# Four-layer token-mixing and feed-forward trunk for prompt and sample tokens

A Trainium2 kernel in Tile, and a series of changes to it. Each change is traced through the code, then its result is given.

The kernel keeps the residual `x` in two halves, A and B, and runs four layers, each a token mixer (pooling, convolution, gated mixing, short convolution) followed by `ffn`. Each `Load` of weights goes by DMA into a raw tile and is split by ACT and DVE (GpSimd subtracts the last `share` columns) into hi and lo tiles, and `mm` accumulates three matmuls per block in PSUM. `Stream.run` walks a list of steps: `fetch` issues loads and splits ahead of the current one, the step's matmuls follow, and pending generators evacuate the PSUM tiles of earlier steps. Longer vector work such as `pool_half(B)` is queued with `S.job` and advanced after the steps by `background`, as far as their `fill` allows. The trunk is written under `tc.manual_schedule()`, and Tile's semaphores and the slot counts of `ap`, `wp` and `pp` order producers and consumers.

## The inputs

The reference program's inputs, by name, type and shape:

~~~text
x_prompt: float32 [1, 512, 1024]
x_sample: float32 [8, 4, 1024]
state_pool: float32 [1, 8, 15, 1024]
state_conv: float32 [1, 8, 30, 1024]
state_shortconv: float32 [1, 8, 2, 1024]
norm_mix: float32 [4, 1024]
norm_ffn: float32 [4, 1024]
norm_final: float32 [1024]
pool_w: float32 [1, 4, 256, 256]
pool_scale: float32 [1, 1024]
conv_w_in: float32 [1, 1024, 2048]
conv_b_in: float32 [1, 2048]
conv_dw: float32 [1, 31, 1024]
conv_dw_b: float32 [1, 1024]
conv_ln_g: float32 [1, 1024]
conv_ln_b: float32 [1, 1024]
conv_w_out: float32 [1, 1024, 1024]
gm_w_in: float32 [1, 1024, 2048]
gm_ln_g: float32 [1, 1024]
gm_ln_b: float32 [1, 1024]
gm_w_s: float32 [1, 4, 128, 128]
gm_b_s: float32 [1, 4, 128]
gm_w_out: float32 [1, 1024, 1024]
sc_w_in: float32 [1, 1024, 3072]
sc_conv: float32 [1, 3, 1024]
sc_w_out: float32 [1, 1024, 1024]
ffn_w_in: float32 [4, 1024, 5632]
ffn_w_out: float32 [4, 2816, 1024]
~~~

## The kernel

This version passes the check below.

~~~python
from contextlib import ExitStack
import concourse.bass as bass
import concourse.tile as tile
from concourse import mybir
from concourse._compat import with_exitstack
from concourse.masks import make_identity
F32 = mybir.dt.float32
F32R = mybir.dt.float32r
I32 = mybir.dt.int32
AF = mybir.ActivationFunctionType
ALU = mybir.AluOpType
PSUM = bass.MemoryType.PSUM
P = 128
D = 1024
NC = D // P
SEQ = 512
DB, DS = 8, 4
NS = DB * DS
DFF = 2816
NF = DFF // P
HF = NF // 2
DEPTH = 4
EPS = 1e-6
WIN = (2, 4, 8, 16)
PB, CB, SB = 15, 30, 2
CW, SW = 31, 3
CH = 128
NG = 4
HP = SEQ // 2
HW = (HP, HP + NS)
HO = (0, HP)
NT = SEQ + NS
TW = HP + NS
C_MIX = 0
C_FFN = C_MIX + DEPTH * NC
C_FIN = C_FFN + DEPTH * NC
C_PSC = C_FIN + NC
C_CB = C_PSC + NC
C_DW = C_CB + 2 * NC
C_DWB = C_DW + CW * NC
C_LNG = C_DWB + NC
C_LNB = C_LNG + NC
C_SC = C_LNB + NC
N_COL = C_SC + SW * NC
PM = {
    "first": (0, P, P), "same": (512, P, P), "new": (1024, NS, NS),
    "state": (1152, NS, DB * PB), "prev": (1280, 16, P),
}
PM_COLS = 1536
@with_exitstack
def trunk_kernel(
    ctx: ExitStack,
    tc: tile.TileContext,
    xA, xB, xt, xs, g0, pmc, par, st_pool, st_conv, st_sc,
    w_pool, w_cin, w_cout, w_gin, w_gout, w_sin, w_sout, w_fin, w_fout,
    gm_g, gm_b, wsT, wsS, gm_bs,
    o_y, o_pp, o_ps, o_psn, o_cp, o_cs, o_vp, o_vs, o_sp, o_ss,
):
    nc = tc.nc
    A, B = 0, 1
    cp = ctx.enter_context(tc.tile_pool(name="cp", bufs=1))
    ap = ctx.enter_context(tc.tile_pool(name="ap", bufs=NBUF))
    wp = ctx.enter_context(tc.tile_pool(name="wp", bufs=1))
    sp = ctx.enter_context(tc.tile_pool(name="sp", bufs=1))
    pp = ctx.enter_context(tc.tile_pool(name="pp", bufs=8, space=PSUM))
    ctx.enter_context(tc.manual_schedule())
    dve, act, pool = nc.vector, nc.scalar, nc.gpsimd
    def T(name, dt=F32):
        return ap.tile([P, TW], dt, tag="A", name=name)
    def PS(name):
        return pp.tile([P, 512], F32, tag="ps", name=name)
    def b3(v, n=DB):
        return v.rearrange("p (b l) -> p b l", b=n)
    x = [cp.tile([P, NC, HW[h]], F32, tag=f"x{h}", name=f"x{h}") for h in (A, B)]
    colsT = cp.tile([P, N_COL], F32, tag="par", name="colsT")
    cpre = cp.tile([P, NC, CB], F32, tag="cpre", name="cpre")
    ones = cp.tile([P, P], F32, tag="ones", name="ones")
    dve.memset(ones, 1.0)
    def col(i):
        return colsT[:, i : i + 1]
    class Step:
        def __init__(self, loads, mm, evac, flush=False, fill=0.0):
            self.loads, self.mm, self.evac = loads, mm, evac
            self.flush, self.fill = flush, fill
    class Load:
        def __init__(self, src, n, name, share=0):
            self.src, self.n, self.name, self.share = src, n, name, share
            self.raw = self.hi = self.lo = None
        def dma(self):
            self.raw = wp.tile([P, 1024], F32, tag="raw", name=f"raw_{self.name}", bufs=NRAW)[:, : self.n]
            nc.sync.dma_start(self.raw, self.src)
        def high(self):
            self.hi = wp.tile([P, 1024], F32R, tag="hi", name=f"hi_{self.name}", bufs=AHI + 1)[:, : self.n]
            act.copy(self.hi, self.raw)
        def low(self):
            n, k = self.n, self.n - self.share
            raw = self.raw
            self.lo = wp.tile([P, 1024], F32R, tag="lo", name=f"lo_{self.name}", bufs=ALO + 1)[:, :n]
            dve.tensor_sub(self.lo[:, :k], raw[:, :k], self.hi[:, :k].bitcast(F32))
            if self.share:
                pool.tensor_sub(self.lo[:, k:], raw[:, k:], self.hi[:, k:].bitcast(F32))
        def tiles(self):
            for k in range(self.n // P):
                s = slice(k * P, (k + 1) * P)
                yield self.hi[:, s], self.lo[:, s]
    class Stream:
        def __init__(self):
            self.steps, self.loads = [], []
            self.nd = self.nh = self.nl = 0
            self.pending, self.jobs, self.credit = [], [], 0.0
        def add(self, loads, mm, evac, flush=False, fill=0.0):
            for l in loads:
                if l not in self.loads[-6:]:
                    self.loads.append(l)
            self.steps.append(Step(loads, mm, evac, flush, fill))
        def do(self, fn):
            self.steps.append(fn)
        def job(self, gen):
            self.jobs.append(gen)
        def background(self, budget):
            self.credit = min(self.credit + budget, 2 * budget)
            while self.jobs and self.credit > 0:
                try:
                    v = next(self.jobs[0])
                except StopIteration:
                    self.jobs.pop(0)
                    continue
                if v is None:
                    return
                self.credit -= v
        def drain(self):
            while self.jobs:
                for _ in self.jobs.pop(0):
                    pass
        def advance(self):
            self.pending = [g for g in self.pending if next(g, self) is not self]
        def fetch(self, cur):
            end = len(self.loads)
            hi, lo = min(cur + 1 + AHI, end), min(cur + 1 + ALO, end)
            while self.nl < lo or self.nh < hi:
                if self.nl < self.nh and self.nl < lo:
                    self.loads[self.nl].low()
                    self.nl += 1
                    continue
                while self.nd < min(self.nl + NRAW, end):
                    self.loads[self.nd].dma()
                    self.nd += 1
                self.loads[self.nh].high()
                self.nh += 1
            while self.nd < min(self.nl + NRAW, end):
                self.loads[self.nd].dma()
                self.nd += 1
        def run(self):
            cur = -1
            for st in self.steps:
                if not isinstance(st, Step):
                    st()
                    continue
                if st.loads:
                    cur = max(cur, self.loads.index(st.loads[0]))
                self.fetch(cur)
                if st.flush:
                    while self.pending:
                        self.advance()
                ps = st.mm([t for l in st.loads for t in l.tiles()])
                self.advance()
                self.pending.append(st.evac(ps))
                self.background(st.fill)
            while self.pending:
                self.advance()
    S = Stream()
    def mm(wt, acts, halves, name):
        ps = {h: PS(f"ps_{name}_{h}") for h in halves}
        last = len(wt) - 1
        for k, (hi, lo) in enumerate(wt):
            for i, (w, part) in enumerate(((hi, 0), (hi, 1), (lo, 0))):
                for h in halves:
                    nc.tensor.matmul(
                        ps[h][:, : HW[h]],
                        w,
                        acts[h][k][part][:, : HW[h]],
                        start=(k == 0 and i == 0),
                        stop=(k == last and i == 2),
                    )
        return ps
    def rsqrt_(ms, shape_of, mk):
        wi, t = mk("ri"), mk("rt")
        wv, tv = shape_of(wi), shape_of(t)
        dve.tensor_scalar(wv.bitcast(I32), ms.bitcast(I32), 1, None, op0=ALU.logical_shift_right)
        dve.tensor_scalar(wv.bitcast(I32), wv.bitcast(I32), -1, -575186465, op0=ALU.mult, op1=ALU.add)
        for k in (64.0, 16.0, 4.0):
            dve.scalar_tensor_tensor(tv, wv, k, wv, op0=ALU.mult, op1=ALU.mult)
            dve.tensor_mul(tv, tv, ms)
            dve.scalar_tensor_tensor(wv, tv, -3.0, wv, op0=ALU.add, op1=ALU.mult)
        return wi
    def col_rsqrt(acc, h, name):
        w = HW[h]
        ps = PS(f"st_{name}")
        nc.tensor.matmul(ps[:, :w], ones, acc[:, :w], start=True, stop=True)
        ms = T(f"ms_{name}")
        dve.tensor_scalar(ms[:, :w], ps[:, :w], 1.0 / D, EPS, op0=ALU.mult, op1=ALU.add)
        return rsqrt_(ms[:, :w], lambda t: t[:, :w], lambda n: T(f"{n}_{name}"))
    class Norm:
        def __init__(self, gcol, name):
            self.g, self.name = gcol, name
            self.acc = [None, None]
            self.hs = [[None] * NC, [None] * NC]
            self.r = [None, None]
            self.sq = {}
        def square(self, h, c):
            w = HW[h]
            q = self.sq[h, c] = T(f"sq_{self.name}_{h}_{c}")
            act.activation(q[:, :w], x[h][:, c, :], AF.Square)
        def add_square(self, h, c, eng):
            w = HW[h]
            q = self.sq.pop((h, c))
            if c == 0:
                self.acc[h] = q
            else:
                eng.tensor_add(self.acc[h][:, :w], self.acc[h][:, :w], q[:, :w])
        def hi(self, h, c):
            t = T(f"hH_{self.name}_{h}_{c}", F32R)
            act.activation(t[:, : HW[h]], x[h][:, c, :], AF.Identity, scale=col(self.g + c))
            self.hs[h][c] = (t, None)
        def lo(self, h, c):
            w = HW[h]
            hi = self.hs[h][c][0]
            t = T(f"hL_{self.name}_{h}_{c}", F32R)
            dve.scalar_tensor_tensor(
                t[:, :w], x[h][:, c, :], col(self.g + c), hi[:, :w].bitcast(F32),
                op0=ALU.mult, op1=ALU.subtract,
            )
            self.hs[h][c] = (hi, t)
        def finish(self, h):
            if self.r[h] is None:
                self.r[h] = col_rsqrt(self.acc[h], h, f"{self.name}_{h}")
    def feed(n, hcs, eng):
        for h, c in hcs:
            n.hi(h, c)
        for h, c in hcs:
            n.square(h, c)
        yield
        for h, c in hcs:
            n.lo(h, c)
        for h, c in hcs:
            n.add_square(h, c, eng)
    def split(src, w, name):
        hi = T(f"H_{name}", F32R)
        lo = T(f"L_{name}", F32R)
        act.copy(hi[:, :w], src)
        return hi, lo
    def split_lo(parts, src, w, eng):
        hi, lo = parts
        eng.tensor_sub(lo[:, :w], src, hi[:, :w].bitcast(F32))
    def add_x(ps, h, c):
        w = HW[h]
        dve.tensor_add(x[h][:, c, :], ps[:, :w], x[h][:, c, :])
    def cols_of(src, name, share):
        return [Load(src[:, i], 1024, f"{name}_{i}", share) for i in range(2)]
    def ffn(layer, n, nxt, halves=(0, 1), rel=False, fill=(0.0, 0.0), tail=0):
        eng = pool if rel else dve
        hn = "".join(map(str, halves))
        for pi, (j0, j1) in enumerate(((0, HF), (HF, NF))):
            K = j1 - j0
            acts = [[None] * K, [None] * K]
            sil = {}
            def gate_evac(ps, j):
                for h in halves:
                    n.finish(h)
                for h in halves:
                    w = HW[h]
                    t = sil[j, h] = T(f"t_{layer}_{j}_{h}")
                    dve.tensor_mul(t[:, :w], ps[h][:, :w], n.r[h][:, :w])
                    act.activation(t[:, :w], t[:, :w], AF.Silu)
                yield
            def up_evac(ps, j, acts, j0):
                q = {}
                for h in halves:
                    w = HW[h]
                    q[h] = T(f"q_{layer}_{j}_{h}")
                    dve.tensor_mul(q[h][:, :w], ps[h][:, :w], n.r[h][:, :w])
                for h in halves:
                    w = HW[h]
                    t = sil.pop((j, h))
                    eng.tensor_mul(q[h][:, :w], q[h][:, :w], t[:, :w])
                    acts[h][j - j0] = split(q[h][:, :w], w, f"p_{layer}_{j}_{h}")
                yield
                for h in halves:
                    w = HW[h]
                    split_lo(acts[h][j - j0], q[h][:, :w], w, eng)
            for j in range(j0, j1):
                lg, lu = cols_of(w_fin[layer, j], f"fi{layer}_{j}_{hn}", 320 if rel else 0)
                S.add([lg], lambda wt, j=j: mm(wt, n.hs, halves, f"g{layer}_{j}"),
                      lambda ps, j=j: gate_evac(ps, j), flush=(j == j0), fill=fill[0])
                S.add([lu], lambda wt, j=j: mm(wt, n.hs, halves, f"u{layer}_{j}"),
                      lambda ps, j=j, acts=acts, j0=j0: up_evac(ps, j, acts, j0), fill=fill[0])
            def out_evac(ps, m, hs, last):
                for h in hs:
                    add_x(ps[h], h, m)
                if last and layer + 1 < DEPTH:
                    yield from feed(nxt, [(h, m) for h in hs], eng)
                elif last:
                    for h in hs:
                        nxt.square(h, m)
                    yield
                    for h in hs:
                        nxt.add_square(h, m, eng)
                yield
            ks = (j0 + (K + 1) // 2, j1)
            lds = []
            for m in range(NC):
                src = w_fout[layer, m]
                nm = f"fo{layer}_{pi}_{m}_{hn}"
                lds.append([
                    Load(src[:, a * P : b * P], (b - a) * P, f"{nm}_{a}", 192 if rel else 0)
                    for a, b in ((j0, ks[0]), ks)
                ])
            seq = [(m, halves) for m in range(NC)]
            if pi == 1 and tail:
                seq = [(m, halves) for m in range(NC - tail)]
                seq += [(m, (h,)) for h in halves for m in range(NC - tail, NC)]
            for i, (m, hs) in enumerate(seq):
                S.add(lds[m],
                      lambda wt, m=m, hs=hs, acts=acts: mm(wt, acts, hs, f"o{layer}_{pi}_{m}"),
                      lambda ps, m=m, hs=hs, last=(pi == 1): out_evac(ps, m, hs, last),
                      flush=(i == 0), fill=fill[1])
    def out_proj(src, acts, n, name, halves=(0, 1), rel=False, fill=0.0, between=None):
        hn = "".join(map(str, halves))
        eng = pool if rel else dve
        def evac(ps, m):
            for h in halves:
                add_x(ps[h], h, m)
            yield from feed(n, [(h, m) for h in halves], eng)
        for q in range(NC // 2):
            for i, l in enumerate(cols_of(src[q], f"{name}_{q}_{hn}", 320 if rel else 0)):
                m = 2 * q + i
                S.add([l], lambda wt, m=m: mm(wt, acts, halves, f"{name}_{m}"),
                      lambda ps, m=m: evac(ps, m), flush=(m == 0), fill=fill)
                if between:
                    between(m)
    blocks = [(A, 0, P), (A, P, P), (B, 0, P), (B, P, P), (B, HP, NS)]
    consts = cp.tile([P, PM_COLS], F32, tag="consts", name="pm")
    def pm(g, kind):
        o, n, _ = PM[kind]
        return consts[:, o + g * n : o + (g + 1) * n]
    def q4(t):
        return [t[:, 256 * g : 256 * (g + 1)] for g in range(NG)]
    ht = []
    t = wp.tile([P, 1024], F32, tag="hi", name="ht_0", bufs=AHI + 1)
    nc.sync.dma_start(t, xt[0])
    ht.append(q4(t))
    ht.append([T(f"ht_1_{g}") for g in range(NG)])
    for g in range(NG):
        act.dma_start(ht[1][g][:, :256], q4(xt[1])[g])
    gBt = wp.tile([P, 1024], F32, tag="lo", name="gB", bufs=ALO + 1)
    nc.sync.dma_start(gBt, g0.partition_broadcast(P)[:, 0, :])
    gB = q4(gBt)
    act.dma_start(consts, pmc)
    wpool = [Load(w_pool[:, i], 1024, f"pool{i}") for i in range(2)]
    wps = {}
    for l in wpool:
        l.dma()
    nc.sync.dma_start(x[A], xA)
    act.dma_start(colsT, par)
    for b in (2, 3):
        ht.append([T(f"ht_{b}_{g}") for g in range(NG)])
        for g in range(NG):
            act.dma_start(ht[b][g][:, :256], q4(xt[b])[g])
    ht.append([T(f"ht_4_{g}") for g in range(NG)])
    stt = [T(f"stp_{g}") for g in range(NG)]
    for g in range(NG):
        pool.dma_start(ht[4][g][:NS, :256], q4(xs)[g])
        pool.dma_start(stt[g][: DB * PB, :256], q4(st_pool)[g])
    nf0 = Norm(C_FFN, "f0")
    def pool_half(h):
        w = HW[h]
        bl = [b for b in range(5) if blocks[b][0] == h]
        nb = len(bl)
        mv = sp.tile([P, nb, 2], F32, tag=f"pmv{h}", name=f"pmv{h}")
        dve.memset(mv, 1.0)
        for i, b in enumerate(bl):
            n = blocks[b][2]
            st = sp.tile([P, NG, 6], F32, tag=f"pst{b}", name=f"pst{b}")
            for g in range(NG):
                dve.bn_stats(out=st[:n, g, :], in_=ht[b][g][:n, :256])
            dve.bn_aggr(out=mv[:n, i, :], in_=st[:n])
            yield 1.4
        ms = sp.tile([P, nb], F32, tag=f"pms{h}", name=f"pms{h}")
        dve.tensor_mul(ms, mv[:, :, 0], mv[:, :, 0])
        dve.scalar_tensor_tensor(ms, ms, EPS, mv[:, :, 1], op0=ALU.add, op1=ALU.add)
        rs = rsqrt_(ms, lambda t: t, lambda n: sp.tile([P, nb], F32, tag=f"p{n}{h}", name=f"p{n}{h}"))
        yield 2.5
        for g in range(NG):
            for i, b in enumerate(bl):
                n = blocks[b][2]
                v = ht[b][g][:n, :256]
                dve.scalar_tensor_tensor(
                    v, v, rs[:n, i : i + 1], gB[g][:n, :256], op0=ALU.mult, op1=ALU.mult
                )
                gs = slice(256 * g, 256 * (g + 1))
                if b == 3:
                    nc.sync.dma_start(o_pp[:, gs], v[P - PB :])
                if b == 4:
                    nc.sync.dma_start(o_psn[:, gs], v)
            yield 1.0
        dact = [None] * NC
        def means(c):
            g = c // 2
            pd = PS(f"pd_{h}_{c}")
            mms = []
            for b in bl:
                _, o, n = blocks[b]
                if n == P:
                    mms.append((ht[b], P, o, P, pm(g, "first" if b == 0 else "same"), True))
                    if b > 0:
                        mms.append((ht[b - 1], P, o, 16, pm(g, "prev"), False))
                else:
                    mms.append((ht[b], NS, o, NS, pm(g, "new")[:NS], True))
                    mms.append((stt, DB * PB, o, NS, pm(g, "state")[: DB * PB], False))
            for i, (t, k, o, n, rhs, start) in enumerate(mms):
                nc.tensor.matmul(
                    pd[:, o : o + n], t[g][:k, (c % 2) * P : (c % 2 + 1) * P], rhs,
                    start=start, stop=(i + 1 == len(mms) or mms[i + 1][5]),
                )
            return pd
        def dsplit(c, pd):
            dact[c] = split(pd[:, :w], w, f"d_{h}_{c}")
            split_lo(dact[c], pd[:, :w], w, dve)
        def project(c):
            g = c // 2
            s = slice((c % 2) * P, (c % 2 + 1) * P)
            wt = [[t[:, s] for t in wps[g, k]] for k in range(2)]
            return mm(wt, {h: dact[2 * g : 2 * g + 2]}, (h,), f"pw_{c}")[h]
        def residual(c, ps):
            dve.scalar_tensor_tensor(
                x[h][:, c, :], ps[:, :w], col(C_PSC + c), x[h][:, c, :], op0=ALU.mult, op1=ALU.add
            )
            return feed(nf0, [(h, c)], pool)
        pend = []
        for c in range(0, NC, 2):
            pds = [means(c), means(c + 1)]
            yield None
            for i in range(2):
                dsplit(c + i, pds[i])
                yield 0.5
        if h == A:
            for g in range(NG):
                for k in range(2):
                    v = wpool[g // 2].raw[:, (g % 2) * 512 + k * 256 : (g % 2) * 512 + (k + 1) * 256]
                    wps[g, k] = split(v, 256, f"wp_{g}_{k}")
                    split_lo(wps[g, k], v, 256, dve)
        prev = None
        for c in range(0, NC, 2):
            pss = [project(c), project(c + 1)]
            yield None
            fs = [residual(c, pss[0]), residual(c + 1, pss[1])]
            for f in fs:
                next(f)
            yield 0.8
            for f in fs:
                next(f, None)
            yield 0.8
    S.do(lambda: [None for _ in pool_half(A)])
    def load_b():
        act.dma_start(x[B], xB)
        act.dma_start(o_ps, st_pool.rearrange("(b l) d -> b l d", b=DB)[:, DS:, :])
        S.job(pool_half(B))
    S.do(load_b)
    n1 = Norm(C_MIX + NC, "n1")
    ffn(0, nf0, n1, (A,), fill=FILL0)
    S.do(S.drain)
    ext = [[None] * NC, [None] * NC]
    cv = [[None] * NC, [None] * NC]
    accm = [None, None]
    cact = [[None] * NC, [None] * NC]
    LS = CB + DS
    def conv_in(h, fill):
        w = HW[h]
        sig, exts = {}, {}
        def gate_evac(ps, c):
            n1.finish(h)
            t = sig[c] = T(f"ct_{h}_{c}")
            dve.tensor_mul(t[:, :w], ps[h][:, :w], n1.r[h][:, :w])
            act.activation(t[:, :w], t[:, :w], AF.Sigmoid, bias=col(C_CB + NC + c))
            yield
        def a_mm(wt, c):
            e = ext[h][c] = T(f"ce_{h}_{c}")
            if h == A:
                pool.memset(e[:, :CB], 0.0)
            else:
                pool.tensor_copy(e[:, :CB], cpre[:, c, :])
                es = exts[c] = T(f"cs_{c}")
                nc.sync.dma_start(es[:, : DB * LS], st_conv[c])
            return mm(wt, n1.hs, (h,), f"ca_{c}")
        def a_evac(ps, c):
            e = ext[h][c]
            q = T(f"cq_{h}_{c}")
            t = sig.pop(c)
            dve.tensor_mul(q[:, :w], ps[h][:, :w], n1.r[h][:, :w])
            ba = col(C_CB + c)
            ev = None
            if h == B:
                ev = b3(exts[c][:, : DB * LS])
                dve.scalar_tensor_tensor(
                    ev[:, :, CB:], b3(q[:, HP:w]), ba, b3(t[:, HP:w]), op0=ALU.add, op1=ALU.mult
                )
            dve.scalar_tensor_tensor(
                e[:, CB : CB + HP], q[:, :HP], ba, t[:, :HP], op0=ALU.add, op1=ALU.mult
            )
            if h == A:
                pool.tensor_copy(cpre[:, c, :], e[:, HP : HP + CB])
            else:
                nc.sync.dma_start(o_cp[:, c, :], e[:, HP : HP + CB])
                nc.sync.dma_start(o_cs[:, c], ev[:, :, DS:])
            S.job(conv_taps(h, c, e, ev))
            if c == NC - 1:
                S.job(conv_norm(h))
            yield
        for c in range(NC):
            la, lg = cols_of(w_cin[c], f"ci{c}_{h}", 320)
            S.add([lg], lambda wt, c=c: mm(wt, n1.hs, (h,), f"cg_{c}"),
                  lambda ps, c=c: gate_evac(ps, c), flush=(c == 0), fill=fill)
            S.add([la], lambda wt, c=c: a_mm(wt, c), lambda ps, c=c: a_evac(ps, c), fill=fill)
    def conv_taps(h, c, e, ev):
        w = HW[h]
        cc = cv[h][c] = T(f"cc_{h}_{c}")
        c2 = T(f"c2_{h}_{c}")
        outs = (cc[:, :HP], c2[:, :HP])
        prs = []
        if ev is not None:
            for t in range(DS):
                pr = T(f"cw_{c}_{t}")
                pv = b3(pr[:, : DB * CW])
                taps = colsT[:, C_DW + c : C_DW + CW * NC : NC].unsqueeze(1).to_broadcast([P, DB, CW])
                pool.tensor_mul(pv, ev[:, :, t : t + CW], taps)
                prs.append(pv)
        for k in range(CW):
            o = outs[k % 2]
            wk = col(C_DW + k * NC + c)
            src = e[:, k : k + HP]
            if k == 0:
                dve.tensor_scalar(o, src, wk, col(C_DWB + c), op0=ALU.mult, op1=ALU.add)
            elif k == 1:
                dve.tensor_scalar(o, src, wk, None, op0=ALU.mult)
            else:
                dve.scalar_tensor_tensor(o, src, wk, o, op0=ALU.mult, op1=ALU.add)
            if k % 2:
                yield 0.8
        if ev is not None:
            for t, pv in enumerate(prs):
                so = b3(cc[:, HP:w])[:, :, t : t + 1]
                dve.tensor_reduce(so, pv, axis=mybir.AxisListType.X, op=ALU.add)
            pool.tensor_scalar(cc[:, HP:w], cc[:, HP:w], col(C_DWB + c), None, op0=ALU.add)
            yield 1.2
        dve.tensor_add(outs[0], outs[0], outs[1])
        if c == 0:
            accm[h] = T(f"cm_{h}")
            act.copy(accm[h][:, :w], cc[:, :w])
        else:
            pool.tensor_add(accm[h][:, :w], accm[h][:, :w], cc[:, :w])
        yield 0.7
    def conv_norm(h):
        w = HW[h]
        yield None
        pm_ = PS(f"cmean_{h}")
        nc.tensor.matmul(pm_[:, :w], ones, accm[h][:, :w], start=True, stop=True)
        yield None
        mu = T(f"cmu_{h}")
        dve.tensor_scalar(mu[:, :w], pm_[:, :w], 1.0 / D, None, op0=ALU.mult)
        av = T(f"cva_{h}")
        sq = []
        for c in range(NC):
            cc = cv[h][c][:, :w]
            dve.tensor_sub(cc, cc, mu[:, :w])
            s = av if c == 0 else T(f"csq_{h}_{c}")
            act.activation(s[:, :w], cc, AF.Square)
            if c:
                pool.tensor_add(av[:, :w], av[:, :w], s[:, :w])
            yield 0.4
        yield None
        yield None
        rs = col_rsqrt(av, h, f"cln_{h}")
        yield 5.0
        for c in range(NC):
            cc = cv[h][c][:, :w]
            dve.tensor_mul(cc, cc, rs[:, :w])
            act.activation(cc, cc, AF.Silu, bias=col(C_LNB + c), scale=col(C_LNG + c))
            cact[h][c] = split(cc, w, f"cn_{h}_{c}")
            yield 0.4
            if c:
                split_lo(cact[h][c - 1], cv[h][c - 1][:, :w], w, dve)
                yield 0.4
        split_lo(cact[h][NC - 1], cv[h][NC - 1][:, :w], w, dve)
    nf1 = Norm(C_FFN + NC, "f1")
    n2 = Norm(C_MIX + 2 * NC, "n2")
    conv_in(A, FILLZ)
    ffn(0, nf0, n1, (B,), rel=True, fill=FILLR)
    S.do(S.drain)
    conv_in(B, FILLZ)
    out_proj(w_cout, cact, nf1, "co", (A,), rel=True, fill=FILLZ)
    ffn(1, nf1, n2, (A,), rel=True, fill=FILLR)
    S.do(S.drain)
    out_proj(w_cout, cact, nf1, "co", (B,))
    ffn(1, nf1, n2, (B,))
    gk = {}
    def gm_consts():
        k = cp.tile([P, PM_COLS], F32, tag="consts", name="gk")
        ws = k[:, :512].rearrange("p (g t) -> p g t", g=NG)
        bs = k[:, 512:1024].rearrange("p (g t) -> p g t", g=NG)
        wss = k[:NS, 1024:1152].rearrange("p (g t) -> p g t", g=NG)
        ident = k[:, 1152:1280]
        make_identity(nc, ident)
        nc.sync.dma_start(ws, wsT)
        nc.sync.dma_start(wss, wsS)
        nc.sync.dma_start(bs, gm_bs.partition_broadcast(P))
        for g in range(NG):
            for w_, n in ((ws, CH), (wss, NS)):
                pool.affine_select(
                    out=w_[:, g, :], in_=w_[:, g, :], pattern=[[1, n]],
                    compare_op=ALU.is_ge, fill=0.0, base=0, channel_multiplier=-1,
                )
        gk.update(ws=ws, bs=bs, wss=wss, ident=ident)
        for nm, src in (("g", gm_g), ("b", gm_b)):
            gk["ln" + nm] = []
            for g in range(NG):
                t = T(f"ln{nm}{g}")
                nc.sync.dma_start(t[:, :256], q4(src)[g].partition_broadcast(P)[:, 0, :])
                gk["ln" + nm].append(t)
    S.do(gm_consts)
    vT = [[None] * NG for _ in blocks]
    bst = [sp.tile([P, NG, 6], F32, tag=f"bst{b}", name=f"bst{b}") for b in range(5)]
    uu = [[None] * NC, [None] * NC]
    vf = [[None] * NC, [None] * NC]
    gact = [[None] * NC, [None] * NC]
    def gm_evac(ps, m):
        for h in (A, B):
            n2.finish(h)
        for h in (A, B):
            w = HW[h]
            t = T(f"gt_{m}_{h}")
            dve.tensor_mul(t[:, :w], ps[h][:, :w], n2.r[h][:, :w])
            act.activation(t[:, :w], t[:, :w], AF.Gelu_apprx_tanh)
            if m < NC:
                vf[h][m] = t
            else:
                uu[h][m - NC] = t
        yield
        if m < NC and m % 2:
            q = m // 2
            pts = {}
            for bb in ((0, 1), (2, 3), (4,)):
                pt = PS(f"vt_{q}_{bb[0]}")
                for j, b in enumerate(bb):
                    h, o, n = blocks[b]
                    pts[b] = pt[:n, j * 256 : (j + 1) * 256]
                    for i in range(2):
                        nc.tensor.transpose(
                            pts[b][:, i * P : (i + 1) * P], vf[h][2 * q + i][:, o : o + n], gk["ident"]
                        )
            yield
            for b, (h, o, n) in enumerate(blocks):
                v = vT[b][q] = T(f"vT_{b}_{q}")
                act.copy(v[:n, :256], pts[b])
            for b, (h, o, n) in enumerate(blocks):
                dve.bn_stats(out=bst[b][:n, q, :], in_=vT[b][q][:n, :256])
            if q == NG - 1:
                S.job(gm_norm())
    def gm_norm():
        mv = sp.tile([P, 5, 2], F32, tag="mv", name="mv")
        dve.memset(mv, 1.0)
        for b, (h, o, n) in enumerate(blocks):
            dve.bn_aggr(out=mv[:n, b, :], in_=bst[b][:n])
        ms = sp.tile([P, 5], F32, tag="gms", name="gms")
        dve.tensor_scalar(ms, mv[:, :, 1], EPS, None, op0=ALU.add)
        rs = rsqrt_(ms, lambda t: t, lambda n: sp.tile([P, 5], F32, tag=f"g{n}", name=f"g{n}"))
        yield 3.0
        for g in range(NG):
            for b, (h, o, n) in enumerate(blocks):
                v = vT[b][g][:n, :256]
                dve.tensor_scalar(
                    v, v, mv[:n, b, 0:1], rs[:n, b : b + 1], op0=ALU.subtract, op1=ALU.mult
                )
            yield 1.5
            for b, (h, o, n) in enumerate(blocks):
                v = vT[b][g][:n, :256]
                (pool if b in (0, 2) else dve).tensor_mul(v, v, gk["lng"][g][:n, :256])
            yield 1.1
            for b, (h, o, n) in enumerate(blocks):
                v = vT[b][g][:n, :256]
                (pool if b in (0, 2) else dve).tensor_add(v, v, gk["lnb"][g][:n, :256])
                if b == 3:
                    nc.sync.dma_start(o_vp[:, g * 256 : (g + 1) * 256], v)
                if b == 4:
                    nc.sync.dma_start(o_vs[:, g * 256 : (g + 1) * 256], v)
            yield 1.1
    def mix_mm(c, h):
        g = c // 2
        pmx = PS(f"mix_{c}_{h}")
        for b, (hb, o, n) in enumerate(blocks):
            if hb == h:
                nc.tensor.matmul(
                    pmx[:, o : o + n], vT[b][g][:n, (c % 2) * P : (c % 2 + 1) * P],
                    gk["ws"][:, g, :] if n == P else gk["wss"][:, g, :], start=True, stop=True,
                )
        return pmx
    def mix_evac(pmx, c, h):
        g = c // 2
        w = HW[h]
        y = T(f"gy_{c}_{h}")
        bs = gk["bs"]
        dve.tensor_add(
            b3(y[:, :HP], 2), b3(pmx[:, :HP], 2), bs[:, g : g + 1, :].to_broadcast([P, 2, CH])
        )
        if h == B:
            dve.tensor_add(
                b3(y[:, HP:w]), b3(pmx[:, HP:w]), bs[:, g : g + 1, :DS].to_broadcast([P, DB, DS])
            )
        dve.tensor_mul(y[:, :w], y[:, :w], uu[h][c][:, :w])
        gact[h][c] = split(y[:, :w], w, f"gy_{c}_{h}")
        return y
    def mix_evacs(pss, hs, c):
        ys = {h: mix_evac(pss[h], c, h) for h in hs}
        yield
        for h in hs:
            split_lo(gact[h][c], ys[h][:, : HW[h]], HW[h], pool if h == A else dve)
    def mix_step(c, hs=(0, 1)):
        S.add([], lambda wt: {h: mix_mm(c, h) for h in hs}, lambda ps: mix_evacs(ps, hs, c), flush=False)
    nf2 = Norm(C_FFN + 2 * NC, "f2")
    for q in range(NC):
        for i, l in enumerate(cols_of(w_gin[q], f"gi{q}", 0)):
            m = 2 * q + i
            S.add([l], lambda wt, m=m: mm(wt, n2.hs, (A, B), f"gv_{m}"),
                  lambda ps, m=m: gm_evac(ps, m), flush=(m == 0), fill=4.5)
            if m == 2 * NC - 3:
                S.do(S.drain)
            if m >= 2 * NC - 2:
                for c in range(4 * i, 4 * i + 4):
                    mix_step(c, (A,))
    out_proj(w_gout, gact, nf2, "go", (A,), between=lambda m: mix_step(m, (B,)))
    out_proj(w_gout, gact, nf2, "go", (B,))
    n3 = Norm(C_MIX + 3 * NC, "n3")
    ffn(2, nf2, n3)
    r2 = [None, None]
    sext = [[None] * NC, [None] * NC]
    sexs = [None] * NC
    sconv = [[None] * NC, [None] * NC]
    sact = [[None] * NC, [None] * NC]
    sgate = {}
    LS3 = SB + DS
    def cg_evac(ps, c):
        for h in (A, B):
            n3.finish(h)
            w = HW[h]
            if c == 0:
                r2[h] = T(f"r2_{h}")
                dve.tensor_mul(r2[h][:, :w], n3.r[h][:, :w], n3.r[h][:, :w])
            t = sgate[h] = T(f"st_{h}_{c}")
            dve.tensor_mul(t[:, :w], ps[h][:, :w], r2[h][:, :w])
        yield
    def xv_mm(wt, c):
        for h in (A, B):
            e = sext[h][c] = T(f"se_{h}_{c}")
            if h == A:
                pool.memset(e[:, :SB], 0.0)
        es = sexs[c] = T(f"ss_{c}")
        nc.sync.dma_start(es[:, : DB * LS3], st_sc[c])
        return mm(wt, n3.hs, (A, B), f"sx_{c}")
    def taps3(out, view, c):
        dve.tensor_scalar(out, view(0), col(C_SC + c), None, op0=ALU.mult)
        for k in range(1, SW):
            dve.scalar_tensor_tensor(
                out, view(k), col(C_SC + k * NC + c), out, op0=ALU.mult, op1=ALU.add
            )
    def xv_evac(ps, c):
        for h in (A, B):
            dve.tensor_mul(sext[h][c][:, SB : SB + HP], ps[h][:, :HP], sgate[h][:, :HP])
        w = HW[B]
        ev = b3(sexs[c][:, : DB * LS3])
        dve.tensor_mul(ev[:, :, SB:], b3(ps[B][:, HP:w]), b3(sgate[B][:, HP:w]))
        pool.tensor_copy(sext[B][c][:, :SB], sext[A][c][:, HP : HP + SB])
        nc.sync.dma_start(o_sp[:, c, :], sext[B][c][:, HP : HP + SB])
        nc.sync.dma_start(o_ss[:, c], ev[:, :, DS:])
        yield
        for h in (A, B):
            y = sconv[h][c] = T(f"sy_{h}_{c}")
            taps3(y[:, :HP], lambda k: sext[h][c][:, k : k + HP], c)
        taps3(b3(y[:, HP:w]), lambda k: ev[:, :, k : k + DS], c)
    def bg_evac(ps, c):
        ts = {}
        for h in (A, B):
            w = HW[h]
            t = ts[h] = T(f"sg_{h}_{c}")
            dve.tensor_mul(t[:, :w], ps[h][:, :w], n3.r[h][:, :w])
        for h in (A, B):
            w = HW[h]
            t = ts[h]
            dve.tensor_mul(t[:, :w], t[:, :w], sconv[h][c][:, :w])
            sact[h][c] = split(t[:, :w], w, f"sy_{h}_{c}")
        yield
        for h in (A, B):
            split_lo(sact[h][c], ts[h][:, : HW[h]], HW[h], dve)
    for c in range(NC):
        lc, lx = cols_of(w_sin[c], f"si{c}", 0)
        S.add([lc], lambda wt, c=c: mm(wt, n3.hs, (A, B), f"sc_{c}"),
              lambda ps, c=c: cg_evac(ps, c), flush=(c == 0))
        S.add([lx], lambda wt, c=c: xv_mm(wt, c), lambda ps, c=c: xv_evac(ps, c))
        if c % 2 == 1:
            for i, l in enumerate(cols_of(w_sin[NC + c // 2], f"sb{c}", 0)):
                S.add([l], lambda wt, cb=c - 1 + i: mm(wt, n3.hs, (A, B), f"sbg_{cb}"),
                      lambda ps, cb=c - 1 + i: bg_evac(ps, cb))
    nf3 = Norm(C_FFN + 3 * NC, "f3")
    out_proj(w_sout, sact, nf3, "so")
    nl = Norm(C_FIN, "nl")
    ffn(3, nf3, nl, tail=2)
    S.run()
    for h in (A, B):
        nl.finish(h)
        w = HW[h]
        for c in range(NC):
            y = T(f"y_{h}_{c}")
            dve.scalar_tensor_tensor(
                y[:, :w], x[h][:, c, :], col(C_FIN + c), nl.r[h][:, :w], op0=ALU.mult, op1=ALU.mult
            )
            (nc.sync if c % 2 else act).dma_start(o_y[c, :, HO[h] : HO[h] + w], y[:, :w])
NRAW, AHI, ALO = 4, 4, 3
NBUF = 104
FILL0 = (1.5, 2.0)
FILLZ = 1.5
FILLR = (1.6, 2.2)
_OUTS = [
    (NC, P, NT), (PB, D), (DB, PB - DS, D), (NS, D), (P, NC, CB), (P, NC, DB, CB),
    (CH, D), (NS, D), (P, NC, SB), (P, NC, DB, SB),
]
def _pool_matrix():
    import numpy as np
    out = np.zeros((P, PM_COLS), np.float32)
    s, t = np.arange(P)[:, None], np.arange(P)[None, :]
    for g, win in enumerate(WIN):
        same = ((s <= t) & (t - s < win)) / win - (s == t)
        first = ((s <= t) & (t - s < win)) / np.minimum(win, t + 1) - (s == t)
        prev = (t + P - s < win) / win
        b, e = s // DS, t // DS
        new = ((b == e) & (s <= t) & (t - s < win)) / win - (s == t)
        state = ((s // PB == e) & (t % DS + PB - s % PB < win)) / win
        for name, m in (("same", same), ("first", first), ("prev", prev), ("new", new), ("state", state)):
            o, n, rows = PM[name]
            out[:rows, o + g * n : o + (g + 1) * n] = m[:rows, :n]
    return out
def _layout(i):
    import numpy as np
    a = {k: np.asarray(v) for k, v in i.items()}
    c = np.ascontiguousarray
    xt = np.concatenate([a["x_prompt"].reshape(SEQ, D), a["x_sample"].reshape(NS, D)], 0)
    fm = xt.T.reshape(NC, P, NT).transpose(1, 0, 2)
    def cols(m):
        m = m.reshape(-1, NC, P)
        return m.transpose(2, 0, 1).reshape(P, -1)
    par = np.concatenate(
        [
            cols(a["norm_mix"]), cols(a["norm_ffn"]), cols(a["norm_final"]), cols(a["pool_scale"]),
            cols(a["conv_b_in"]), cols(a["conv_dw"]), cols(a["conv_dw_b"]), cols(a["conv_ln_g"]),
            cols(a["conv_ln_b"]), cols(a["sc_conv"]),
        ],
        1,
    )
    def state(s, n):
        s = np.concatenate([s[0], np.zeros((DB, DS, D), s.dtype)], 1)
        return c(s.transpose(2, 0, 1).reshape(NC, P, DB * (n + DS)))
    def units(w, order):
        M = w.shape[1]
        t = w.reshape(NC, P, M // P, P)[:, :, order, :]
        t = t.reshape(NC, P, len(order) // 2, 2, P)
        return c(t.transpose(2, 1, 3, 0, 4).reshape(len(order) // 2, P, 2, 1024))
    pair = lambda n: [k * n + j for j in range(n) for k in range(2)]
    w_pool = a["pool_w"][0].reshape(NG, 2, P, 256).transpose(2, 0, 1, 3).reshape(P, 2, 1024)
    gin = list(range(NC, 2 * NC)) + list(range(NC))
    sin = [o for j in range(NC) for o in (NC + j, 2 * NC + j)] + list(range(NC))
    w_fin = np.stack([units(a["ffn_w_in"][l], pair(NF)) for l in range(DEPTH)])
    fo = a["ffn_w_out"].reshape(DEPTH, NF, P, NC, P)
    w_fout = fo.transpose(0, 3, 2, 1, 4).reshape(DEPTH, NC, P, NF * P)
    ws = a["gm_w_s"][0]
    wsT = ws.transpose(2, 0, 1)
    wsS = np.zeros((DB, DS, NG, DB, DS), ws.dtype)
    for b in range(DB):
        wsS[b, :, :, b, :] = ws[:, :DS, :DS].transpose(2, 0, 1)
    ident = list(range(NC))
    return dict(
        xA=c(fm[:, :, :HP]), xB=c(fm[:, :, HP:]), xt=c(xt[:SEQ].reshape(SEQ // P, P, D)), xs=c(xt[SEQ:]), g0=a["norm_mix"][:1], pmc=_pool_matrix(), par=c(par),
        st_pool=a["state_pool"].reshape(DB * PB, D), st_conv=state(a["state_conv"], CB),
        st_sc=state(a["state_shortconv"], SB),
        w_pool=c(w_pool), w_cin=units(a["conv_w_in"][0], pair(NC)),
        w_cout=units(a["conv_w_out"][0], ident), w_gin=units(a["gm_w_in"][0], gin),
        w_gout=units(a["gm_w_out"][0], ident), w_sin=units(a["sc_w_in"][0], sin),
        w_sout=units(a["sc_w_out"][0], ident), w_fin=c(w_fin), w_fout=c(w_fout),
        gm_g=a["gm_ln_g"], gm_b=a["gm_ln_b"], wsT=c(wsT), wsS=c(wsS.reshape(NS, NG, NS)),
        gm_bs=a["gm_b_s"][0],
    )
def kernel(**inputs):
    import numpy as np
    import concourse.bacc as _bacc
    import concourse.tile as _tile
    from concourse import mybir as _mybir
    from concourse.bass_utils import run_bass_kernel_spmd as _run
    laid = _layout(inputs)
    nc = _bacc.Bacc("TRN2", target_bir_lowering=False, num_devices=1)
    arrays, args = {}, []
    for name, v in laid.items():
        arrays[f"in_{name}"] = v
        args.append(nc.dram_tensor(f"in_{name}", v.shape, _mybir.dt.from_np(v.dtype), kind="ExternalInput").ap())
    for i, shape in enumerate(_OUTS):
        args.append(nc.dram_tensor(f"out_{i}", shape, F32, kind="ExternalOutput").ap())
    with _tile.TileContext(nc) as tc:
        trunk_kernel(tc, *args)
    r = _run(nc, [arrays], core_ids=[0])
    y, pp, ps, psn, cp, cs, vp, vs, sp, ss = (r.results[0][f"out_{i}"] for i in range(len(_OUTS)))
    y = y.reshape(D, NT).T
    c = np.ascontiguousarray
    def pst(t):
        return c(t.transpose(2, 1, 0).reshape(1, 1, -1, D))
    def sst(t):
        return c(t.transpose(2, 3, 1, 0).reshape(1, DB, -1, D))
    return (
        c(y[:SEQ].reshape(1, SEQ, D)), c(y[SEQ:].reshape(DB, DS, D)), pp.reshape(1, 1, PB, D), np.concatenate([ps, psn.reshape(DB, DS, D)], 1)[None], pst(cp), sst(cs),
        vp.reshape(1, 1, CH, D), vs.reshape(1, DB, DS, D), pst(sp), sst(ss),
    )
~~~

## The check

Each version is built for the chip and then run in the instruction-level simulator with its race detector on. The run must end, and the outputs must be finite and agree with the reference within bounds. A version can fail by a data race (a PSUM bank conflict among them), a semaphore race, a deadlock, NaN or inf, wrong values, a read of memory that it has not written, or a refusal by the build. The simulator fills memory that was never written with NaN and refuses most reads of bytes that still belong to an earlier tile. Tile gives a tile its slot at its first write; tiles of one tag take their slots in the order in which the code first writes them, while other ready work may be reordered; a deadlock over slots is found when the kernel is built.

## Change 1, to the kernel above

~~~diff
--- before.py
+++ after.py
@@ -156,8 +156,8 @@
                 if not isinstance(st, Step):
                     st()
                     continue
-                if st.loads:
-                    cur = max(cur, self.loads.index(st.loads[0]))
+                for l in st.loads:
+                    cur = max(cur, self.loads.index(l))
                 self.fetch(cur)
                 if st.flush:
                     while self.pending:
@@ -428,8 +428,11 @@
             split_lo(dact[c], pd[:, :w], w, dve)
         def project(c):
             g = c // 2
-            s = slice((c % 2) * P, (c % 2 + 1) * P)
-            wt = [[t[:, s] for t in wps[g, k]] for k in range(2)]
+            src = wpool[g // 2]
+            wt = []
+            for k in range(2):
+                s = slice((g % 2) * 512 + k * 256 + (c % 2) * P, (g % 2) * 512 + k * 256 + (c % 2 + 1) * P)
+                wt.append((src.hi[:, s], src.lo[:, s]))
             return mm(wt, {h: dact[2 * g : 2 * g + 2]}, (h,), f"pw_{c}")[h]
         def residual(c, ps):
             dve.scalar_tensor_tensor(
@@ -444,11 +447,9 @@
                 dsplit(c + i, pds[i])
                 yield 0.5
         if h == A:
-            for g in range(NG):
-                for k in range(2):
-                    v = wpool[g // 2].raw[:, (g % 2) * 512 + k * 256 : (g % 2) * 512 + (k + 1) * 256]
-                    wps[g, k] = split(v, 256, f"wp_{g}_{k}")
-                    split_lo(wps[g, k], v, 256, dve)
+            for l in wpool:
+                l.high()
+                l.low()
         prev = None
         for c in range(0, NC, 2):
             pss = [project(c), project(c + 1)]
@@ -822,8 +823,8 @@
                 y[:, :w], x[h][:, c, :], col(C_FIN + c), nl.r[h][:, :w], op0=ALU.mult, op1=ALU.mult
             )
             (nc.sync if c % 2 else act).dma_start(o_y[c, :, HO[h] : HO[h] + w], y[:, :w])
-NRAW, AHI, ALO = 4, 4, 3
-NBUF = 104
+NRAW, AHI, ALO = 4, 3, 2
+NBUF = 110
 FILL0 = (1.5, 2.0)
 FILLZ = 1.5
 FILLR = (1.6, 2.2)
~~~

The change stores the split pool weights in the wpool loads' own hi and lo tiles, advances cur to a step's last load, lowers AHI and ALO by one and raises NBUF to 110. Two things are to be checked: whether hi and lo slots held until pool_half(B) ends leave enough for the ffn(0) loads before it, and whether the larger ap pool fits in SBUF.

With `ALO` at 2, `low()` declares the lo tag with three slots. `gB` takes the first, and `l.low()` in `pool_half(A)` takes two for `wpool`. All three are read again in half B: `gB` by the scaling loop, the others by `project`. `load_b` only queues that half with `S.job(pool_half(B))`.

The first ffn(0) step calls `self.fetch(cur)`, which emits `low()` of load 0 ahead of `self.background(st.fill)`. Its `dve.tensor_sub` is the fourth lo write. The work that finishes with `gB` reaches DVE later, under `tc.manual_schedule()`, and the Trainium skill's page "TensorE: Matmul & The Clock Gate" calls VectorE's queue strict FIFO. The subtraction waits for `gB`, and the last reads of `gB` wait behind the subtraction.

SBUF is no obstacle: 110 × 1152 + 11 × 4096 = 171776 bytes per partition replace 104 × 1152 + 13 × 4096 = 173056. A second fault, four lo tiles live in ffn(3)'s `tail=2` steps, lies three layers later, so the first ffn(0) step stops first.

Verdict: it deadlocks.

Result: the version deadlocked.

~~~text
DeadlockException: Deadlock detected!
Tile raw_fi0_2_0_0_378 (needed by I-379, InstDMACopy from kernel.py::91) is waiting for a slot of tag 'raw' of pool 'wp' (bufs=4); all of that tag's slots are held by raw_fi0_0_0_0_366, raw_fi0_0_0_1_368, raw_fi0_1_0_0_370, raw_fi0_1_0_1_372.
Tile lo_fi0_0_0_0_376 (needed by I-377, InstTensorTensor from kernel.py::99) is waiting for a slot of tag 'lo' of pool 'wp' (bufs=3); all of that tag's slots are held by gB_89, lo_pool0_239, lo_pool1_243.
Tile hi_fi0_1_0_0_386 (needed by I-387, InstTensorCopy from kernel.py::94) is waiting for a slot of tag 'hi' of pool 'wp' (bufs=4); all of that tag's slots are held by hi_fi0_0_0_0_374, hi_fi0_0_0_1_380, hi_pool0_237, hi_pool1_241.
If the tiles on a line above must be live at the same time, raise bufs= for their tag or give some of them another tag.
[cut]
~~~

## Change 2, to the kernel above

~~~diff
--- before.py
+++ after.py
@@ -87,15 +87,14 @@
             self.src, self.n, self.name, self.share = src, n, name, share
             self.raw = self.hi = self.lo = None
         def dma(self):
-            self.raw = wp.tile([P, 1024], F32, tag="raw", name=f"raw_{self.name}", bufs=NRAW)[:, : self.n]
+            self.raw = wp.tile([P, 1024], F32, tag="raw", name=f"raw_{self.name}")[:, : self.n]
             nc.sync.dma_start(self.raw, self.src)
-        def high(self):
-            self.hi = wp.tile([P, 1024], F32R, tag="hi", name=f"hi_{self.name}", bufs=AHI + 1)[:, : self.n]
-            act.copy(self.hi, self.raw)
-        def low(self):
+        def split(self):
             n, k = self.n, self.n - self.share
             raw = self.raw
-            self.lo = wp.tile([P, 1024], F32R, tag="lo", name=f"lo_{self.name}", bufs=ALO + 1)[:, :n]
+            self.hi = wp.tile([P, 1024], F32R, tag="hi", name=f"hi_{self.name}")[:, :n]
+            act.copy(self.hi, raw)
+            self.lo = wp.tile([P, 1024], F32R, tag="lo", name=f"lo_{self.name}")[:, :n]
             dve.tensor_sub(self.lo[:, :k], raw[:, :k], self.hi[:, :k].bitcast(F32))
             if self.share:
                 pool.tensor_sub(self.lo[:, k:], raw[:, k:], self.hi[:, k:].bitcast(F32))
@@ -106,7 +105,7 @@
     class Stream:
         def __init__(self):
             self.steps, self.loads = [], []
-            self.nd = self.nh = self.nl = 0
+            self.nd = self.ns = 0
             self.pending, self.jobs, self.credit = [], [], 0.0
         def add(self, loads, mm, evac, flush=False, fill=0.0):
             for l in loads:
@@ -134,31 +133,23 @@
                     pass
         def advance(self):
             self.pending = [g for g in self.pending if next(g, self) is not self]
-        def fetch(self, cur):
-            end = len(self.loads)
-            hi, lo = min(cur + 1 + AHI, end), min(cur + 1 + ALO, end)
-            while self.nl < lo or self.nh < hi:
-                if self.nl < self.nh and self.nl < lo:
-                    self.loads[self.nl].low()
-                    self.nl += 1
-                    continue
-                while self.nd < min(self.nl + NRAW, end):
-                    self.loads[self.nd].dma()
-                    self.nd += 1
-                self.loads[self.nh].high()
-                self.nh += 1
-            while self.nd < min(self.nl + NRAW, end):
-                self.loads[self.nd].dma()
-                self.nd += 1
         def run(self):
             cur = -1
             for st in self.steps:
                 if not isinstance(st, Step):
                     st()
                     continue
-                if st.loads:
-                    cur = max(cur, self.loads.index(st.loads[0]))
-                self.fetch(cur)
+                for l in st.loads:
+                    cur = max(cur, self.loads.index(l))
+                while self.nd < min(cur + 1 + AHEAD, len(self.loads)):
+                    self.loads[self.nd].dma()
+                    self.nd += 1
+                while self.ns < min(cur + 1 + AHEAD, len(self.loads)):
+                    self.loads[self.ns].split()
+                    self.ns += 1
+                while self.nd < min(cur + 1 + AHEAD + WBUF, len(self.loads)):
+                    self.loads[self.nd].dma()
+                    self.nd += 1
                 if st.flush:
                     while self.pending:
                         self.advance()
@@ -346,18 +337,17 @@
     def q4(t):
         return [t[:, 256 * g : 256 * (g + 1)] for g in range(NG)]
     ht = []
-    t = wp.tile([P, 1024], F32, tag="hi", name="ht_0", bufs=AHI + 1)
+    t = wp.tile([P, 1024], F32, tag="hi", name="ht_0")
     nc.sync.dma_start(t, xt[0])
     ht.append(q4(t))
     ht.append([T(f"ht_1_{g}") for g in range(NG)])
     for g in range(NG):
         act.dma_start(ht[1][g][:, :256], q4(xt[1])[g])
-    gBt = wp.tile([P, 1024], F32, tag="lo", name="gB", bufs=ALO + 1)
+    gBt = wp.tile([P, 1024], F32, tag="lo", name="gB")
     nc.sync.dma_start(gBt, g0.partition_broadcast(P)[:, 0, :])
     gB = q4(gBt)
     act.dma_start(consts, pmc)
     wpool = [Load(w_pool[:, i], 1024, f"pool{i}") for i in range(2)]
-    wps = {}
     for l in wpool:
         l.dma()
     nc.sync.dma_start(x[A], xA)
@@ -428,8 +418,11 @@
             split_lo(dact[c], pd[:, :w], w, dve)
         def project(c):
             g = c // 2
-            s = slice((c % 2) * P, (c % 2 + 1) * P)
-            wt = [[t[:, s] for t in wps[g, k]] for k in range(2)]
+            src = wpool[g // 2]
+            wt = []
+            for k in range(2):
+                s = slice((g % 2) * 512 + k * 256 + (c % 2) * P, (g % 2) * 512 + k * 256 + (c % 2 + 1) * P)
+                wt.append((src.hi[:, s], src.lo[:, s]))
             return mm(wt, {h: dact[2 * g : 2 * g + 2]}, (h,), f"pw_{c}")[h]
         def residual(c, ps):
             dve.scalar_tensor_tensor(
@@ -444,11 +437,8 @@
                 dsplit(c + i, pds[i])
                 yield 0.5
         if h == A:
-            for g in range(NG):
-                for k in range(2):
-                    v = wpool[g // 2].raw[:, (g % 2) * 512 + k * 256 : (g % 2) * 512 + (k + 1) * 256]
-                    wps[g, k] = split(v, 256, f"wp_{g}_{k}")
-                    split_lo(wps[g, k], v, 256, dve)
+            for l in wpool:
+                l.split()
         prev = None
         for c in range(0, NC, 2):
             pss = [project(c), project(c + 1)]
@@ -822,8 +812,9 @@
                 y[:, :w], x[h][:, c, :], col(C_FIN + c), nl.r[h][:, :w], op0=ALU.mult, op1=ALU.mult
             )
             (nc.sync if c % 2 else act).dma_start(o_y[c, :, HO[h] : HO[h] + w], y[:, :w])
-NRAW, AHI, ALO = 4, 4, 3
-NBUF = 104
+WBUF = 4
+AHEAD = 3
+NBUF = 110
 FILL0 = (1.5, 2.0)
 FILLZ = 1.5
 FILLR = (1.6, 2.2)
~~~

The change merges high() and low() into split(), replaces fetch() with loops over AHEAD and WBUF, drops the per-tile bufs arguments, and has project read wpool's hi and lo directly. Two things are to be checked: whether wp gives raw, hi and lo the slots their simultaneously live tiles need, and whether gB and the wpool tiles can stay until pool_half(B) without blocking work it waits on.

`wp` is still opened with `bufs=1`; `WBUF = 4` appears only in the prefetch bound `cur + 1 + AHEAD + WBUF`. With the per-tile arguments gone, raw, hi and lo have one slot each. Both `wpool` loads call `l.dma()` before any split, so the second raw tile needs the slot of the first. That slot is free only after the first entry's `split()` has done its `act.copy` and its `dve.tensor_sub`.

The subtraction writes a lo tile, and the only lo slot belongs to `gB`. Half B's scaling loop still reads `gB`, and half B is queued only after `pool_half(A)` has been emitted in full. Under `tc.manual_schedule()` its DVE work stands behind the subtraction. The circle is closed: the second raw DMA waits for the first raw tile, that tile for the subtraction, the subtraction for `gB`, and `gB` for work behind the subtraction. One slot would also fail next, since half A's `project` needs the second entry's lo tile while half B still wants the first's.

Verdict: it deadlocks.

Result: the version deadlocked.

~~~text
DeadlockException: Deadlock detected!
Tile raw_pool1_94 (needed by I-95, InstDMACopy from kernel.py::91) is waiting for a slot of tag 'raw' of pool 'wp' (bufs=1); all of that tag's slots are held by raw_pool0_92.
Tile lo_pool0_239 (needed by I-240, InstTensorTensor from kernel.py::98) is waiting for a slot of tag 'lo' of pool 'wp' (bufs=1); all of that tag's slots are held by gB_89.
If the tiles on a line above must be live at the same time, raise bufs= for their tag or give some of them another tag.
  line 903, in kernel: with _tile.TileContext(nc) as tc:
~~~

## Change 3, to the kernel above

~~~diff
--- before.py
+++ after.py
@@ -156,8 +156,8 @@
                 if not isinstance(st, Step):
                     st()
                     continue
-                if st.loads:
-                    cur = max(cur, self.loads.index(st.loads[0]))
+                for l in st.loads:
+                    cur = max(cur, self.loads.index(l))
                 self.fetch(cur)
                 if st.flush:
                     while self.pending:
@@ -822,8 +822,8 @@
                 y[:, :w], x[h][:, c, :], col(C_FIN + c), nl.r[h][:, :w], op0=ALU.mult, op1=ALU.mult
             )
             (nc.sync if c % 2 else act).dma_start(o_y[c, :, HO[h] : HO[h] + w], y[:, :w])
-NRAW, AHI, ALO = 4, 4, 3
-NBUF = 104
+NRAW, AHI, ALO = 4, 3, 2
+NBUF = 110
 FILL0 = (1.5, 2.0)
 FILLZ = 1.5
 FILLR = (1.6, 2.2)
~~~

The change makes cur follow the last load of a step instead of the first, lowers AHI and ALO to 3 and 2, and raises NBUF to 110. Two things are to be checked: whether a two-load step's matmuls can run when fetch issues later lo tiles ahead of them, and whether the loads that ffn's tail=2 steps revisit can all be served from ALO + 1 lo slots.

In a step with loads i and i+1, `cur` is i+1 and `fetch` emits lo tiles through i+3: four tiles for three slots. The fourth waits for load i's tile. Load i holds blocks 0 to 5 of eleven, and their acts are split before the step. Even at a flush the only act still to be split is block 10, which load i+1 covers. Load i's matmuls therefore run and its slot returns.

With `tail=2`, ffn(3) ends in the steps (6, A), (7, A), (6, B), (7, B), over two loads each of `lds[6]` and `lds[7]`. Both lo tiles of `lds[6]` are read until (6, B), and the first of `lds[7]` until (7, B). These fill all three slots, and the second of `lds[7]` gets none, so (7, A) cannot finish. (6, B) comes after (7, A), and the Trainium skill's page "TensorE: Matmul & The Clock Gate" says matmuls start and complete in program order. No slot is ever returned.

Verdict: it deadlocks.

Result: the version deadlocked.

~~~text
DeadlockException: Deadlock detected!
Tile lo_fo3_1_7_01_17_25993 (needed by I-25994, InstTensorTensor from kernel.py::99) is waiting for a slot of tag 'lo' of pool 'wp' (bufs=3); all of that tag's slots are held by lo_fo3_1_6_01_11_25905, lo_fo3_1_6_01_17_25909, lo_fo3_1_7_01_11_25989.
If the tiles on a line above must be live at the same time, raise bufs= for their tag or give some of them another tag.
  line 912, in kernel: with _tile.TileContext(nc) as tc:
~~~

## Change 4, to the kernel above

~~~diff
--- before.py
+++ after.py
@@ -60,7 +60,7 @@
     A, B = 0, 1
     cp = ctx.enter_context(tc.tile_pool(name="cp", bufs=1))
     ap = ctx.enter_context(tc.tile_pool(name="ap", bufs=NBUF))
-    wp = ctx.enter_context(tc.tile_pool(name="wp", bufs=1))
+    wp = ctx.enter_context(tc.tile_pool(name="wp", bufs=WBUF))
     sp = ctx.enter_context(tc.tile_pool(name="sp", bufs=1))
     pp = ctx.enter_context(tc.tile_pool(name="pp", bufs=8, space=PSUM))
     ctx.enter_context(tc.manual_schedule())
@@ -87,15 +87,14 @@
             self.src, self.n, self.name, self.share = src, n, name, share
             self.raw = self.hi = self.lo = None
         def dma(self):
-            self.raw = wp.tile([P, 1024], F32, tag="raw", name=f"raw_{self.name}", bufs=NRAW)[:, : self.n]
+            self.raw = wp.tile([P, 1024], F32, tag="raw", name=f"raw_{self.name}")[:, : self.n]
             nc.sync.dma_start(self.raw, self.src)
-        def high(self):
-            self.hi = wp.tile([P, 1024], F32R, tag="hi", name=f"hi_{self.name}", bufs=AHI + 1)[:, : self.n]
-            act.copy(self.hi, self.raw)
-        def low(self):
+        def split(self):
             n, k = self.n, self.n - self.share
             raw = self.raw
-            self.lo = wp.tile([P, 1024], F32R, tag="lo", name=f"lo_{self.name}", bufs=ALO + 1)[:, :n]
+            self.hi = wp.tile([P, 1024], F32R, tag="hi", name=f"hi_{self.name}")[:, :n]
+            act.copy(self.hi, raw)
+            self.lo = wp.tile([P, 1024], F32R, tag="lo", name=f"lo_{self.name}")[:, :n]
             dve.tensor_sub(self.lo[:, :k], raw[:, :k], self.hi[:, :k].bitcast(F32))
             if self.share:
                 pool.tensor_sub(self.lo[:, k:], raw[:, k:], self.hi[:, k:].bitcast(F32))
@@ -106,7 +105,7 @@
     class Stream:
         def __init__(self):
             self.steps, self.loads = [], []
-            self.nd = self.nh = self.nl = 0
+            self.nd = self.ns = 0
             self.pending, self.jobs, self.credit = [], [], 0.0
         def add(self, loads, mm, evac, flush=False, fill=0.0):
             for l in loads:
@@ -134,31 +133,23 @@
                     pass
         def advance(self):
             self.pending = [g for g in self.pending if next(g, self) is not self]
-        def fetch(self, cur):
-            end = len(self.loads)
-            hi, lo = min(cur + 1 + AHI, end), min(cur + 1 + ALO, end)
-            while self.nl < lo or self.nh < hi:
-                if self.nl < self.nh and self.nl < lo:
-                    self.loads[self.nl].low()
-                    self.nl += 1
-                    continue
-                while self.nd < min(self.nl + NRAW, end):
-                    self.loads[self.nd].dma()
-                    self.nd += 1
-                self.loads[self.nh].high()
-                self.nh += 1
-            while self.nd < min(self.nl + NRAW, end):
-                self.loads[self.nd].dma()
-                self.nd += 1
         def run(self):
             cur = -1
             for st in self.steps:
                 if not isinstance(st, Step):
                     st()
                     continue
-                if st.loads:
-                    cur = max(cur, self.loads.index(st.loads[0]))
-                self.fetch(cur)
+                for l in st.loads:
+                    cur = max(cur, self.loads.index(l))
+                while self.nd < min(cur + 1 + AHEAD, len(self.loads)):
+                    self.loads[self.nd].dma()
+                    self.nd += 1
+                while self.ns < min(cur + 1 + AHEAD, len(self.loads)):
+                    self.loads[self.ns].split()
+                    self.ns += 1
+                while self.nd < min(cur + 1 + AHEAD + WBUF, len(self.loads)):
+                    self.loads[self.nd].dma()
+                    self.nd += 1
                 if st.flush:
                     while self.pending:
                         self.advance()
@@ -346,18 +337,15 @@
     def q4(t):
         return [t[:, 256 * g : 256 * (g + 1)] for g in range(NG)]
     ht = []
-    t = wp.tile([P, 1024], F32, tag="hi", name="ht_0", bufs=AHI + 1)
-    nc.sync.dma_start(t, xt[0])
-    ht.append(q4(t))
-    ht.append([T(f"ht_1_{g}") for g in range(NG)])
-    for g in range(NG):
-        act.dma_start(ht[1][g][:, :256], q4(xt[1])[g])
-    gBt = wp.tile([P, 1024], F32, tag="lo", name="gB", bufs=ALO + 1)
+    for b, tag in ((0, "hi"), (1, "hi")):
+        t = wp.tile([P, 1024], F32, tag=tag, name=f"ht_{b}")
+        (nc.sync if b == 0 else act).dma_start(t, xt[b])
+        ht.append(q4(t))
+    gBt = wp.tile([P, 1024], F32, tag="lo", name="gB")
     nc.sync.dma_start(gBt, g0.partition_broadcast(P)[:, 0, :])
     gB = q4(gBt)
     act.dma_start(consts, pmc)
     wpool = [Load(w_pool[:, i], 1024, f"pool{i}") for i in range(2)]
-    wps = {}
     for l in wpool:
         l.dma()
     nc.sync.dma_start(x[A], xA)
@@ -428,8 +416,11 @@
             split_lo(dact[c], pd[:, :w], w, dve)
         def project(c):
             g = c // 2
-            s = slice((c % 2) * P, (c % 2 + 1) * P)
-            wt = [[t[:, s] for t in wps[g, k]] for k in range(2)]
+            src = wpool[g // 2]
+            wt = []
+            for k in range(2):
+                s = slice((g % 2) * 512 + k * 256 + (c % 2) * P, (g % 2) * 512 + k * 256 + (c % 2 + 1) * P)
+                wt.append((src.hi[:, s], src.lo[:, s]))
             return mm(wt, {h: dact[2 * g : 2 * g + 2]}, (h,), f"pw_{c}")[h]
         def residual(c, ps):
             dve.scalar_tensor_tensor(
@@ -444,11 +435,8 @@
                 dsplit(c + i, pds[i])
                 yield 0.5
         if h == A:
-            for g in range(NG):
-                for k in range(2):
-                    v = wpool[g // 2].raw[:, (g % 2) * 512 + k * 256 : (g % 2) * 512 + (k + 1) * 256]
-                    wps[g, k] = split(v, 256, f"wp_{g}_{k}")
-                    split_lo(wps[g, k], v, 256, dve)
+            for l in wpool:
+                l.split()
         prev = None
         for c in range(0, NC, 2):
             pss = [project(c), project(c + 1)]
@@ -822,8 +810,9 @@
                 y[:, :w], x[h][:, c, :], col(C_FIN + c), nl.r[h][:, :w], op0=ALU.mult, op1=ALU.mult
             )
             (nc.sync if c % 2 else act).dma_start(o_y[c, :, HO[h] : HO[h] + w], y[:, :w])
-NRAW, AHI, ALO = 4, 4, 3
-NBUF = 104
+WBUF = 4
+AHEAD = 3
+NBUF = 110
 FILL0 = (1.5, 2.0)
 FILLZ = 1.5
 FILLR = (1.6, 2.2)
~~~

The change gives wp bufs=WBUF, merges the load splits into split(), paces loads by AHEAD, puts ht_1 under hi, and has project read wpool's hi and lo directly. Two things are to be checked: whether ffn(0)'s early loads get hi and lo slots while ht_1, gB and wpool await pool_half(B), and whether two-load steps can proceed when splits issued before them exceed WBUF live tiles.

Every tag of `wp` has four slots. In hi, half B's `means` reads ht_1 (`ht[b - 1]` at block 2) through c = 7, and its `project` reads both `wpool` tiles, so ffn(0) has one slot. Step n carries load n and first emits `split()` of load n+3. The hi copy of load 11, emitted at step 8, thus waits for step 10's matmuls. Behind it on ACT, and behind the subtraction that reads it on DVE, stand the evacuations from step 7 on and every `dsplit`.

Fills of 1.5 bring half B to `means(0)` and `means(1)` after step 7, and to two more after each of steps 8 and 9. PSUM then holds steps 7, 8, 9 and means 0 to 4, all eight slots. `means(5)` waits for an evacuation, and step 10 follows it on PE, whose matmuls keep program order (the Trainium skill, "TensorE: Matmul & The Clock Gate"). The circle is closed.

Two-load steps issue five hi tiles for four slots, but come only after 22 one-load steps.

Verdict: it deadlocks.

Result: the version deadlocked.

~~~text
DeadlockException: Deadlock detected!
Tile hi_fi0_5_0_1_754 (needed by I-755, InstTensorCopy from kernel.py::96) is waiting for a slot of tag 'hi' of pool 'wp' (bufs=4); all of that tag's slots are held by hi_fi0_5_0_0_705, hi_pool0_231, hi_pool1_235, ht_1_81.
Tile pd_1_5_863 (needed by I-864, InstMatmult from kernel.py::409) is waiting for a slot of tag 'ps' of pool 'pp' (bufs=8); all of that tag's slots are held by pd_1_0_740, pd_1_1_747, pd_1_2_799, pd_1_3_806, pd_1_4_856, ps_g0_4_0_760, ps_u0_3_0_711, ps_u0_4_0_819.
Tile raw_fi0_7_0_1_758 (needed by I-759, InstDMACopy from kernel.py::91) is waiting for a slot of tag 'raw' of pool 'wp' (bufs=4); all of that tag's slots are held by raw_fi0_5_0_1_580, raw_fi0_6_0_0_622, raw_fi0_6_0_1_667, raw_fi0_7_0_0_709.
[cut]
~~~

## Change 5, to the kernel above

~~~diff
--- before.py
+++ after.py
@@ -822,8 +822,8 @@
                 y[:, :w], x[h][:, c, :], col(C_FIN + c), nl.r[h][:, :w], op0=ALU.mult, op1=ALU.mult
             )
             (nc.sync if c % 2 else act).dma_start(o_y[c, :, HO[h] : HO[h] + w], y[:, :w])
-NRAW, AHI, ALO = 4, 4, 3
-NBUF = 104
+NRAW, AHI, ALO = 4, 3, 2
+NBUF = 110
 FILL0 = (1.5, 2.0)
 FILLZ = 1.5
 FILLR = (1.6, 2.2)
~~~

The change lowers AHI from 4 to 3 and ALO from 4 - 1 to 2, which removes one hi and one lo slot, and raises NBUF from 104 to 110. Two things are to be checked: whether the loads that ffn's tail=2 steps use twice can be served from ALO + 1 lo slots, and whether the larger ap pool and the smaller wp pool together fit in SBUF.

`low()` declares lo with `bufs=ALO + 1`, now three, and `fetch` takes lo two loads past `cur`. `ffn(3, nf3, nl, tail=2)` ends with the steps (6, A), (7, A), (6, B), (7, B). `lds[6]` and `lds[7]` hold two loads each, of six and five blocks, and each load is read by an A step and again by a B step. At (6, A) `cur` is the fourth load from the end, so lo tiles exist for both loads of `lds[6]` and the first of `lds[7]`: three tiles, three slots.

At (7, A) `fetch` issues `low()` of the last load. The `lds[6]` tiles are read until (6, B) and the first `lds[7]` tile until (7, B). Both steps follow (7, A) in PE's program order, and (7, A) needs the lo tile that has no slot. The circle is closed.

Space is sufficient: `ap` and `wp` take 110 × 1152 + 11 × 4096 = 171776 bytes per partition against 104 × 1152 + 13 × 4096 = 173056 before.

Verdict: it deadlocks.

Result: the version deadlocked.

~~~text
DeadlockException: Deadlock detected!
Tile lo_fo3_1_7_01_17_26035 (needed by I-26036, InstTensorTensor from kernel.py::99) is waiting for a slot of tag 'lo' of pool 'wp' (bufs=3); all of that tag's slots are held by lo_fo3_1_6_01_11_25905, lo_fo3_1_6_01_17_25985, lo_fo3_1_7_01_11_25989.
If the tiles on a line above must be live at the same time, raise bufs= for their tag or give some of them another tag.
  line 912, in kernel: with _tile.TileContext(nc) as tc:
~~~
